# A change to a kernel

A Trainium2 kernel in raw Bass. Each change is traced through the code before it is run; then its result is given, and at the end why.

## The inputs

From the reference program:

~~~python
D_MODEL = 1024
BATCH = 1
SEQ = 512
DEPTH = 1
HGRN_HEADS = 4
HGRN_HEAD_DIM = 128
HGRN_WIDTH = HGRN_HEADS * HGRN_HEAD_DIM
HGRN_CHUNK = 64
FOX_HEADS = 8
FOX_HEAD_DIM = 64
FOX_WIDTH = FOX_HEADS * FOX_HEAD_DIM
FOX_QBLOCK = 128
PEER_HEADS = 8
PEER_DK = 256
PEER_DK_HALF = PEER_DK // 2
N_KEYS = 128
N_EXPERTS = N_KEYS * N_KEYS
PEER_TOPK = 16
PEER_CHUNK = 128
RMS_EPS = 1e-6
_IN_SIZES = (HGRN_WIDTH, HGRN_WIDTH, HGRN_WIDTH, HGRN_WIDTH,
             FOX_WIDTH, FOX_WIDTH, FOX_WIDTH, FOX_HEADS,
             D_MODEL, D_MODEL)
IN_WIDTH = sum(_IN_SIZES)
IN_SPLITS = tuple(int(v) for v in np.cumsum(_IN_SIZES)[:-1])
kernel_name = "hgrn2_fox_gated_peer_block"
_drawn_inputs = setup_inputs
def setup_inputs(seed: int = 0) -> dict:
    key = jax.random.key(seed)
    ks = jax.random.split(key, 16)
    f32 = jnp.float32
    nrm = lambda k, shape, s: jax.random.normal(k, shape, f32) * s
    return {
        "x": nrm(ks[0], (BATCH, SEQ, D_MODEL), 1.0),
        "norm_mix_w": 1.0 + nrm(ks[1], (DEPTH, D_MODEL), 0.02),
        "w_in": nrm(ks[2], (DEPTH, D_MODEL, IN_WIDTH), D_MODEL ** -0.5),
        "hgrn_lb_logits": nrm(ks[3], (DEPTH + 1, HGRN_WIDTH), 0.5),
        "hgrn_norm_w": 1.0 + nrm(ks[4], (DEPTH, HGRN_WIDTH), 0.02),
        "fox_f_bias": 2.0 + nrm(ks[5], (DEPTH, FOX_HEADS), 0.5),
        "w_branch_hgrn": nrm(ks[6], (DEPTH, HGRN_WIDTH, D_MODEL), HGRN_WIDTH ** -0.5),
        "w_branch_fox": nrm(ks[7], (DEPTH, FOX_WIDTH, D_MODEL), FOX_WIDTH ** -0.5),
        "w_out": nrm(ks[8], (DEPTH, D_MODEL, D_MODEL), D_MODEL ** -0.5),
        "norm_ffn_w": 1.0 + nrm(ks[9], (DEPTH, D_MODEL), 0.02),
        "peer_w_q": nrm(ks[10], (DEPTH, D_MODEL, PEER_HEADS * PEER_DK), D_MODEL ** -0.5),
        "peer_sub_keys": nrm(ks[11], (DEPTH, PEER_HEADS, 2, N_KEYS, PEER_DK_HALF), PEER_DK_HALF ** -0.5),
        "peer_u": nrm(ks[12], (DEPTH, N_EXPERTS, D_MODEL), D_MODEL ** -0.5),
        "peer_v": nrm(ks[13], (DEPTH, N_EXPERTS, D_MODEL), 0.5),
        "norm_final_w": 1.0 + nrm(ks[14], (D_MODEL,), 0.02),
    }
def setup_inputs(seed=0):
    import zlib
    import numpy as np
    out = dict(_drawn_inputs(seed))
    spreads = {}
    factors = {'hgrn_norm_w': 3.012, 'norm_final_w': 2.874}
    for name, (base, spread) in spreads.items():
        noise = np.random.default_rng([zlib.crc32(name.encode()), seed]).standard_normal(out[name].shape)
        drawn = base * np.exp(spread * noise) if base else spread * noise
        out[name] = __import__('jax').numpy.asarray(drawn.astype(out[name].dtype))
    for name, factor in factors.items():
        out[name] = (out[name] * factor).astype(out[name].dtype)
    return out
~~~

## The kernel

This version passes the check below. Parts that the changes do not touch are left out, as marked.

~~~python
import concourse.bass as bass
from concourse import mybir
from contextlib import ExitStack
F32 = mybir.dt.float32
F32R = mybir.dt.float32r
BF16 = mybir.dt.bfloat16
U32 = mybir.dt.uint32
ALU = mybir.AluOpType
ACT = mybir.ActivationFunctionType
AX = mybir.AxisListType
P = 128
D = 1024
T = 512
KD = D // P
NT = T // P
HH, HF = 4, 8
DHF = 64
FR = 64 + HF
PH = 8
NK = 128
NC = NK
TOPK = 16
EPS = 1e-6
W = KD * P
LOWEST = -3.0e38
RAW, SPL, RING = 4, 8, 4
LEAD = 4
EARLY = 2
LOAD_LEAD = 7
COL_HF = [512 + P * i for i in range(4)]
COL_HQ = [P * i for i in range(4)]
COL_HI = [1024 + P * i for i in range(4)]
COL_FV = [3072 + P * i for i in range(4)]
COL_FF = [None]
COL_FQ = [2048 + P * i for i in range(4)]
COL_FK = [2560 + P * i for i in range(4)]
COL_GATES = [3592 + P * i for i in range(16)]
COL_HG = [1536 + P * i for i in range(4)]
COLS = COL_HF + COL_HQ + COL_HI + COL_FV + COL_FF + COL_FQ + COL_FK + COL_GATES[:12] + COL_HG + COL_GATES[12:]
N_IN = len(COLS)
# ... lines 41 to 44 left out
NQ = PH * 2
U0 = WQ0 + NQ
V0 = U0 + NC
N_UNITS = V0 + NC
LEVELS = 7
HGRN_HALF = 64
EV_OFFX, EV_OFFY, EV_DIAG, EV_OUT, EV = 2, 3, 9, 10, 11
HG_STEP0 = 10
FX_STEP0 = 32
ON_STEP = [HG_STEP0 + (EV * (h + 1) - 1) // 2 for h in range(HH)]
ROOT_STEP = 34
ROW_STEP = [35, 36, 41, 42]
FIRST = 6
PAIRS_FX = HF // 2
SCORES_STEP = [FX_STEP0] + [FX_STEP0 + 3 * p - 1 for p in range(1, PAIRS_FX)]
BLOCKS = [(0, 3), (0, 2), (0, 0), (1, 3), (1, 2), (1, 0), (0, 1), (1, 1)]
BLOCK_MAX = [1, 3, 3, 4, 6, 6, 7, 8]
SCALED = [6, 4, 5, 7]
P_AT = {3: 0, 2: 512, 0: 896, 1: 1024}
PT_AT = {0: 0, 1: 512, 3: 896, 2: 1024}
TB = 32
QUAD = 4
TS = 3
DT = T - P
S0 = TS * P
TILES = [3, 0, 1, 2]
SLOTS = PH * TOPK
ROWS = 6
NQUAD = DT // QUAD
HOTS = 4
PAIRS = 3
AWS = 3
LAST = 2
KEPT = 8
WARM = 5
def expert_chunk(step):
    return (step - KEPT) % NC
def exp_events(e):
    k = e % EV
    return (e // EV) * (LEVELS + 1) + (k if k <= EV_OFFY else min(k - 1, LEVELS + 1))
def level_of(e):
    k = e % EV
    if e >= EV * HH or k in (EV_OFFX, EV_OFFY, EV_DIAG, EV_OUT):
        return None
    return k if k < EV_OFFX else k - 2
def gate_no(n):
    if GA0 <= n < HG0:
        return n - GA0
    return n - GA0 - 4 if HG0 + 4 <= n < N_IN else None
def hgrn_slots(n):
    lo = 2 * (n - HG_STEP0)
    return [e for e in (lo, lo + 1) if 0 <= e < EV * HH]
def exp_slot(e):
    return ((e // EV) * LEVELS + level_of(e)) % 3
def spl_slot(n):
    return n % SPL if n < U0 else n % RING
def spl_before(n):
    return max([m for m in range(max(0, n - SPL), n) if spl_slot(m) == spl_slot(n)], default=None)
def build(nc, xT, w_in, w_ff, c_head, norm_mix, lb_logits, hgrn_norm, fox_bias, w_a, w_b, w_out, norm_ffn, w_q, keys,
          u_t, u_rows, v_tab, norm_final, c_f32, c_mask, c_iota, y):
    gates_d = nc.dram_tensor("gates_raw", (16, P, T), F32, kind="Internal").ap()
    scores_d = nc.dram_tensor("key_scores", (NT, P, NQ, NK), F32, kind="Internal").ap()
    gelu_d = nc.dram_tensor("gelu_ux", (NC, P, DT), F32, kind="Internal").ap()
    dense_d = nc.dram_tensor("dense_gates", (DT // TB, P, NC * TB), F32, kind="Internal").ap()
    outer = ExitStack()
    def sb(ctx, name, shape, dt=F32):
        return ctx.enter_context(nc.sbuf_tensor(name, shape, dt))
    def sem(name):
        return outer.enter_context(nc.semaphore(name))
    with outer:
# ... lines 115 to 121 left out
        bank = [outer.enter_context(nc.psum_tensor(f"bank{i}", [P, T], F32)) for i in range(6)]
        x_rows = outer.enter_context(nc.psum_tensor("x_rows", [P, 2, T], F32))
# ... lines 124 to 126 left out
        def spl(n, part, cols):
            s = spl_slot(n)
            return spl_a[:, part, s, cols] if s < RING else spl_b[:, part, s - RING, cols]
# ... lines 130 to 164 left out
        def loads_before(n, s):
            return sum(2 if BR0 <= m < WO0 else 1 for m in range(s, n + 1, RAW))
        def last_step(n):
            return n | 3 if HI0 <= n < FF0 else n
        def split_hi(eng, n):
            s = n % RAW
            eng.wait_ge(unit_loaded[s], 16 * loads_before(n, s))
            if spl_before(n) is not None:
                eng.wait_ge(unit_used, last_step(spl_before(n)) + 1)
            eng.activation(spl(n, 0, slice(0, W)), raw[:, s, :], ACT.Copy).then_inc(hi_done, 1)
        def split_lo(eng, n):
            eng.wait_ge(hi_done, n + 1)
            eng.tensor_tensor(spl(n, 1, slice(0, W)), raw[:, n % RAW, :],
                              spl(n, 0, slice(0, W)).bitcast(F32), ALU.subtract).then_inc(lo_done, 1)
        def passes(out, w_hi, w_lo, x_hi, x_lo, first, last):
            nc.tensor.matmul(out, w_hi, x_hi, start=first, stop=False)
            nc.tensor.matmul(out, w_hi, x_lo, start=False, stop=False)
            return nc.tensor.matmul(out, w_lo, x_hi, start=False, stop=last)
        def unit_product(out, n, src, chunks=None, cols=slice(0, T)):
            for k in range(KD):
                if chunks:
                    chunks[0].wait_ge(chunks[1], k + 1)
                c = slice(k * P, (k + 1) * P)
                ins = passes(out, spl(n, 0, c), spl(n, 1, c), src[:, 0, k, cols], src[:, 1, k, cols],
                             k == 0, k == KD - 1)
            return ins
        ctx = ExitStack()
        with ctx:
# ... lines 193 to 249 left out
            def pbank(n):
                return bank[n] if n < FIRST else bank[n % 2]
            def level_view(buf, h_size):
                return buf.rearrange("p (b u x) -> p b u x", u=2, x=h_size)
# ... lines 254 to 273 left out
                def store_gate(n):
                    g = gate_no(n)
                    if g is not None:
                        sp.wait_ge(proj_out[n % 2], n // 2 + 1)
                        sp.dma_start(gates_d[g, :, :], spill[:, g % 2, :]).then_inc(spilled[g % 2], 16)
# ... lines 279 to 296 left out
                def link(ins):
                    steps[0] += 1
                    ins.then_inc(pchain, 1)
                    pool.wait_ge(pchain, steps[0])
# ... lines 301 to 322 left out
            def fox_scores(a, i):
                if i == 3:
                    return bank[[4, 2][a]][:, :]
                if i == 1:
                    return bank[[6, 7][a]][:, 0:256]
                return bank[[5, 3][a]][:, 0:384] if i == 2 else bank[[5, 3][a]][:, 384:512]
            def fox_probs(a, i):
                return [probs, probs_b][a][:, P_AT[i]:P_AT[i] + (i + 1) * P]
            def fox_tr_bank(a, j):
                if j == 0:
                    return bank[[4, 2][a]][:, :]
                if j == 2:
                    return bank[6][:, 256 * a:256 * a + 256]
                return bank[[5, 3][a]][:, 0:384] if j == 1 else bank[[5, 3][a]][:, 384:512]
            def fox_probs_t(a, j):
                if a == 1 and j == 2:
                    return lev[:, 2, 0:256]
                return [probs_t, probs_tb][a][:, PT_AT[j]:PT_AT[j] + (NT - j) * P]
            def act_fox_exp(act_e, p):
                if p:
                    act_e.wait_ge(fx_tr, 5 * p)
                for b, (a, i) in enumerate(BLOCKS):
                    act_e.wait_ge(fx_max, 8 * p + BLOCK_MAX[b])
                    act_e.activation(fox_probs(a, i), fox_scores(a, i), ACT.Exp, bias=stat[:, 0, b:b + 1],
                                     accum_out=stat[:, 1, b:b + 1]).then_inc(fx_exp, 1)
                act_e.wait_ge(fx_inv, p + 1)
                for b in SCALED:
                    x = fox_probs(*BLOCKS[b])
                    act_e.activation(x, x, ACT.Copy, scale=stat[:, 2, b:b + 1]).then_inc(fx_scaled, 1)
            def act_fox_trout(act_e, p):
                if p:
                    act_e.wait_ge(fx_pv, p)
                for a in range(2):
                    for x in range(2):
                        act_e.wait_ge(fx_tr, 5 * p + 2 * a + x + 1)
                        act_e.activation([probs_t, probs_tb][a][:, x * T:(x + 1) * T],
                                         bank[[4 + x, 2 + x][a]][:, :], ACT.Copy).then_inc(fx_trout, 1)
                act_e.wait_ge(fx_tr, 5 * p + 5)
                for a in range(2):
                    act_e.activation(fox_probs_t(a, 2), fox_tr_bank(a, 2), ACT.Copy).then_inc(fx_trout, 1)
            def mean_bank(h):
                return bank[4 if h < HH - 1 else 7][:, :]
            def decay_bank(e):
                return bank[5 + exp_slot(e)][:, :]
# ... lines 367 to 386 left out
            def unit_of_step(n):
                if n < HG_STEP0:
                    return n + LEAD + 2
                return n + LEAD if n >= HG_STEP0 + 2 else None
            def scalar_mixers(act_e):
# ... lines 392 to 395 left out
                for k in range(KD):
                    act_e.wait_ge(x_in[k // 2], 16)
                    act_e.activation(act[:, 0, k, :], late[:, k, :], ACT.Copy, scale=nrm[:, 0, k:k + 1]) \
                        .then_inc(xw_hi, 1)
                    if k == 1:
                        act_e.wait_ge(first_in, 16)
                        act_e.activation(spl(0, 0, half_cols[0]), raw[:, 0, half_cols[0]], ACT.Copy) \
                            .then_inc(first_hi, 1)
                        act_e.wait_ge(unit_loaded[0], 16)
                        act_e.activation(spl(0, 0, half_cols[1]), raw[:, 0, half_cols[1]], ACT.Copy) \
                            .then_inc(hi_done, 1)
                split_hi(act_e, 1)
# ... lines 408 to 420 left out
                for n in range(N_IN):
# ... lines 422 to 434 left out
                    elif n < FF0:
# ... lines 436 to 439 left out
                        v = hv if n < FV0 else fv
                        act_e.activation(v[:, i, :], pbank(n)[:, :], ACT.Copy, scale=rs_col[:, i:i + 1]) \
                            .then_inc(proj_out[n % 2], 1)
                    elif HG0 <= n < HG0 + 4:
# ... lines 444 to 474 left out
                def link(ins):
                    steps[0] += 1
                    ins.then_inc(chain, 1)
                    dve.wait_ge(chain, steps[0])
# ... lines 479 to 512 left out
                def pre1(e):
                    l = level_of(e)
                    if l is None:
                        return
                    hs = 64 >> l
                    c = level_view(cum[:, e // EV, :], hs)
                    o = level_view(decay_bank(e), hs)
                    mid = c[:, :, 0, hs - 1:hs].to_broadcast([P, T // (2 * hs), hs])
                    if exp_events(e) >= 3:
                        dve.wait_ge(hg_pre, exp_events(e) - 2)
                    dve.tensor_tensor(o[:, :, 1, :], c[:, :, 1, :], mid, ALU.subtract)
                    dve.tensor_tensor(o[:, :, 0, :], mid, c[:, :, 0, :], ALU.subtract).then_inc(hg_diff, 1)
# ... lines 525 to 568 left out
                def fox_norm(p):
                    dve.wait_ge(fx_score, p + 1)
                    for b, (a, i) in enumerate(BLOCKS):
                        dve.tensor_reduce(stat[:, 0, b:b + 1], fox_scores(a, i), AX.X, ALU.max, negate=True) \
                            .then_inc(fx_max, 1)
                    dve.wait_ge(fx_exp, 8 * p + 4)
                    link(dve.reciprocal(stat[:, 2, 0:4], stat[:, 1, 0:4]))
                    for b in range(4):
                        x = fox_probs(*BLOCKS[b])
                        dve.tensor_scalar(x, x, stat[:, 2, b:b + 1], None, ALU.mult).then_inc(fx_norm, 1)
                    dve.wait_ge(fx_exp, 8 * p + 8)
                    dve.reciprocal(stat[:, 2, 4:8], stat[:, 1, 4:8]).then_inc(fx_inv, 1)
                def fox_out(p):
                    dve.wait_ge(fx_pv, p + 1)
                    dve.tensor_copy(ab[:, 4 + p, :], bank[7][:, :]).then_inc(fx_out, 1)
# ... lines 584 to 714 left out
                def half_blocks(b, k, q):
                    for i in range(T // HGRN_HALF):
                        c = slice(i * HGRN_HALF, (i + 1) * HGRN_HALF)
                        rows = slice(i % 2 * HGRN_HALF, (i % 2 + 1) * HGRN_HALF)
                        ins = nc.tensor.matmul(b[rows, c], k[:, c], q[:, c], start=True, stop=True)
                    return ins
# ... lines 721 to 792 left out
                def fox_pv(p):
                    pe.wait_ge(fx_trout, 6 * (p + 1))
                    if p == 0:
                        pe.wait_ge(on_mean, HH)
                    for j in range(NT):
                        for a in range(2):
                            h = 2 * p + a
                            ins = nc.tensor.matmul(bank[7][DHF * a:DHF * (a + 1), j * P:T],
                                                   fv[:, j, h * DHF:(h + 1) * DHF], fox_probs_t(a, j),
                                                   start=j == 0, stop=j == NT - 1)
                    ins.then_inc(fx_pv, 1)
# ... lines 804 to 835 left out
        with ctx:
# ... lines 837 to 858 left out
            def store_scores(sp, j):
                sp.wait_ge(sc_out, j + 1)
                sp.dma_start(scores_d[:, :, j, :].rearrange("i p k -> p i k"), scs[:, j % 2, :, :]) \
                    .then_inc(sc_stored[j % 2], 16)
            def sync_queries(sp):
                def gates(c):
                    sp.wait_ge(spilled[c % 2], 16 * ((KD + c) // 2 + 1))
                    for b in range(2):
                        sp.dma_start(gate[:, c % 2, b, :], gates_d[KD * b + c, :, :]).then_inc(gate_in[c % 2], 16)
                def x_chunk(c):
                    sp.dma_start(xbuf[:, c % 2, :], xT[c * P:(c + 1) * P, :]).then_inc(xres_in[c % 2], 16)
# ... lines 870 to 892 left out
            def gpsimd_queries(pool):
                for n in range(BR0, U0):
                    split_lo(pool, n + LEAD)
            def scalar_queries(act_e):
                for k in range(KD):
                    act_e.wait_ge(g_done, k + 1 if k < HH else HH)
                    act_e.wait_ge(row_done, k + 1 if k < HH else HH)
                    if k >= HH:
                        act_e.wait_ge(fx_out, k - HH + 1)
                    act_e.activation(abs_[:, 0, k, :], ab[:, k, :], ACT.Copy).then_inc(ab_hi, 1)
                for n in range(BR0, U0):
                    split_hi(act_e, n + LEAD)
                    if n < WO0:
# ... lines 906 to 909 left out
                        act_e.wait_ge(m_ready, c + 1)
                        act_e.activation(act[:, 0, c, :], mbuf[:, c % 2, :], ACT.Copy).then_inc(m_hi, 1)
                    elif n < WQ0:
                        c = n - WO0
# ... lines 914 to 921 left out
                        act_e.wait_ge(hw_ready, c + 1)
                        act_e.activation(abs_[:, 0, c, :], mbuf[:, c % 2, :], ACT.Copy).then_inc(hw_hi, 1)
                    else:
                        k = n - WQ0
# ... lines 926 to 928 left out
                        if k < KD:
                            act_e.wait_ge(x2_ready, k + 1)
                            act_e.activation(act[:, 0, k, :], mbuf[:, k % 2, :], ACT.Copy).then_inc(x2_hi, 1)
            def vector_queries(dve):
                for c in range(KD):
# ... lines 934 to 969 left out
                def scores_out(j):
                    dve.wait_ge(sc_mm, j + 1)
                    if j >= 2:
                        dve.wait_ge(sc_stored[j % 2], 16 * (j // 2))
                    dve.tensor_copy(scs[:, j % 2, :, :],
                                    bank[2 + j % 2][:, :].rearrange("p (i k) -> p i k", i=NT)) \
                        .then_inc(sc_out, 1)
# ... lines 977 to 1018 left out
                def key_scores(j):
                    if j == 0:
                        pe.wait_ge(keys_in, 16)
                    pe.wait_ge(qt_ready, j + 1)
                    if j >= 2:
                        pe.wait_ge(sc_out, j - 1)
                    for i in range(NT):
                        c = slice(i * P, (i + 1) * P)
                        ins = nc.tensor.matmul(bank[2 + j % 2][:, c], qt[:, j % 2, c], key_t[:, j, :],
                                               start=True, stop=True)
                    ins.then_inc(sc_mm, 1)
                def token_rows(k):
                    pe.wait_ge(x2_ready, k + 1)
                    nc.tensor.transpose(x_rows[:, k // 4, k % 4 * P:(k % 4 + 1) * P],
                                        mbuf[:, k % 2, S0:S0 + P], ident).then_inc(x2_tr, 1)
# ... lines 1034 to 1053 left out
            def _(sp):
                sync_mixers(sp)
                sync_queries(sp)
            @block.gpsimd
            def _(pool):
                gpsimd_mixers(pool)
                gpsimd_queries(pool)
            @block.scalar
            def _(act_e):
                scalar_mixers(act_e)
                scalar_queries(act_e)
            @block.vector
            def _(dve):
                vector_mixers(dve)
                vector_queries(dve)
            @block.tensor
            def _(pe):
                tensor_mixers(pe)
                tensor_queries(pe)
        first_half.close()
        mixbuf = sb(outer, "mixbuf", [P, 2 * NC * TB])
        stage = mixbuf[:, :].rearrange("p (s c t) -> p s c t", s=2, c=NC)
        gates_in = mixbuf[:, 0:8 * DT].rearrange("p (s b c t) -> p s b c t", s=2, c=4, t=TB)
        gelu_in = mixbuf[:, 8 * DT:16 * DT].rearrange("p (s c t) -> p s c t", s=2, c=4)
        rows = sb(outer, "rows", [P, ROWS, D])
        aws = sb(outer, "aws", [P, 2, AWS, DT], F32R)
        expert = sb(outer, "expert", [P, SLOTS], U32)
        z_row = sb(outer, "z_row", [P, SLOTS])
        g_row = sb(outer, "g_row", [P, SLOTS])
        a_row = sb(outer, "a_row", [P, SLOTS])
        v_rows = v_tab.rearrange("a b d -> (a b) d")
        mix_in = [sem("mix_in0"), sem("mix_in1")]
        gelu_stored = [sem(f"gelu_stored{i}") for i in range(4)]
        expert_ready = sem("expert_ready")
        row_in = [sem(f"row_in{i}") for i in range(ROWS)]
        row_used = sem("row_used")
        z_gelu, a_ready = sem("z_gelu"), sem("a_ready")
        def mix_gates(sp, part_no):
            half, c = part_no % 2, expert_chunk(4 * part_no)
            sp.dma_start(gates_in[:, half, :, :, :].rearrange("p b c t -> p b (c t)"),
                         dense_d[:, :, c * TB:(c + 4) * TB].rearrange("b p x -> p b x")) \
                .then_inc(mix_in[half], 16)
        def mix_gelu(sp, part_no):
            half, c = part_no % 2, expert_chunk(4 * part_no)
            for s in range(4):
                sp.wait_ge(gelu_stored[s], 16 * (c // 4 + 1))
            sp.dma_start(gelu_in[:, half, :, :], gelu_d[c:c + 4, :, :].rearrange("c p t -> p c t")) \
                .then_inc(mix_in[half], 16)
        def gather(pool, g):
            if g < SLOTS:
                pool.wait_ge(expert_ready, g // (2 * TOPK) + 1)
            if g >= ROWS:
                pool.wait_ge(row_used, g - ROWS + 1)
            s = g % SLOTS
            pool.indirect_dma_start(out=rows[:, g % ROWS, :], out_offset=None,
                                    in_=u_rows[:, :] if g < SLOTS else v_rows,
                                    in_offset=bass.IndirectOffsetOnAxis(ap=expert[:, s:s + 1], axis=0)) \
                .then_inc(row_in[g % ROWS], 16)
        def u_dot(dve, g, x):
            row = rows[:, g % ROWS, :]
            dve.wait_ge(row_in[g % ROWS], 16 * (g // ROWS + 1))
            dve.scalar_tensor_tensor(out=row, in0=row, scalar=1.0, in1=x, op0=ALU.mult, op1=ALU.mult,
                                     accum_out=z_row[:, g:g + 1]).then_inc(row_used, 1)
        ctx = ExitStack()
        with ctx:
            gl = sb(ctx, "gl", [P, 4, DT])
            lists = sb(ctx, "lists", [P, 8 * NK])
            knock = lists[:, 0:4 * NK]
            cand = lists[:, 4 * NK:8 * NK].rearrange("p (h a b) -> p h a b", h=2, a=TOPK)
            pick = lists[:, :].rearrange("p (l a b) -> p l a b", l=4, a=TOPK)
            top_v1 = sb(ctx, "top_v1", [P, 2, TOPK])
            top_i = sb(ctx, "top_i", [P, 2, 2, TOPK], U32)
            pair_v = sb(ctx, "pair_v", [P, 2, PH, TOPK])
            pair_i = sb(ctx, "pair_i", [P, 2, TOPK], U32)
            rank_f = sb(ctx, "rank_f", [P, 2, 2, TOPK])
            slot = sb(ctx, "slot", [P, 2, 3, PH, TOPK])
            expert_f = sb(ctx, "expert_f", [P, 2, TOPK])
            slot_t = sb(ctx, "slot_t", [P, 3, DT])
            iota_f = sb(ctx, "iota_f", [P, P])
            scb = sb(ctx, "scb", [P, PAIRS, 2, 2, NK])
            aw = scb[:, :, :, :, :].rearrange("p m h s k -> p (m h s k)")[:, 0:2 * DT].rearrange("p (j t) -> p j t", j=2)
            hot = sb(ctx, "hot", [P, HOTS, 2, QUAD, NK])
            hot_words = hot[:, :, :, :, :].rearrange("p q s t k -> p (q s t k)")
            acc = hot_words[:, 0:2 * D].rearrange("p (h d) -> p h d", h=2)
            final_w = lists[:, :].rearrange("p (h d) -> p h d", h=2)
            square = hot_words[:, 2 * D:3 * D].rearrange("p (h d) -> p h d", h=2)
            fin = sb(ctx, "fin", [P, NT, 6])
            iota_in, iota_ready = sem("iota_in"), sem("iota_ready")
            sc_loaded = [sem(f"sc_loaded{i}") for i in range(PAIRS)]
            heads_read = sem("heads_read")
            z_free = sem("z_free")
            tk_shift, tk_exp, tk_slots, tk_tr = sem("tk_shift"), sem("tk_exp"), sem("tk_slots"), sem("tk_tr")
            tchain = sem("tchain")
            hot_ready, hotg_ready = sem("hot_ready"), sem("hotg_ready")
            quad_done = sem("quad_done")
            quad_out = sem("quad_out")
            stage_stored = [sem("stage_stored0"), sem("stage_stored1")]
            def small(at):
                return bank[3][:, at:at + 4 * TOPK]
            iota = bank[3][:, 0:P]
            rank = small(P).bitcast(U32).rearrange("p (a s k) -> p a s k", a=2, s=2)
            key_f = small(P + 4 * TOPK).rearrange("p (a s k) -> p a s k", a=2, s=2)
            top_v0 = bank[3][:, P + 8 * TOPK:P + 10 * TOPK].rearrange("p (a k) -> p a k", a=2)
            gsum = bank[3][:, P + 10 * TOPK:P + 10 * TOPK + 2 * PH].rearrange("p (s h) -> p s h", s=2)
            GATES_MIX_AT = [119, 122]
            FINAL_W_AT = 96
            SCORES_AT = [0, 0, 0, 8, 14, 19, 24, 30, 35, 41, 46, 52, 58, 64, 70, 76]
            EXP_AT = [20, 41, 63, 85]
            SLOTS_AT = [None, 43, 65, 91]
            GATHER_AT = [6, 6, 6, 7, 7, 7, 8, 11, 12, 13, 14, 15, 16, 17, 18, 20, 21, 22, 22, 23, 25, 26, 27, 27,
                         28, 29, 30, 31, 32, 33, 33, 34, 35, 36, 37, 38, 39, 39, 40, 41, 42, 43, 44, 45, 46, 47,
                         49, 50, 51, 52, 54, 55, 56, 57, 59, 60, 61, 63, 64, 65, 66, 68, 69, 71, 72, 73, 75, 76,
                         77, 79, 80, 81, 83, 84, 90, 90, 91, 91, 92, 92, 93, 94, 94, 95, 95, 96, 96, 97, 97, 98,
                         98, 99, 99, 100, 100, 101, 101, 102, 102, 103, 103, 104, 104, 105, 105, 106, 106, 107,
                         107, 108, 108, 109, 109, 110, 110, 111, 111, 112, 112, 113, 113, 114, 114, 115, 115, 116,
                         116, 117]
            PAIR_DOTS = [0, 2, 4, 4, 6, 6, 6, 6, 6, 4, 4, 4, 4, 4, 4, 4]
            PAIR_QUADS = [0, 0, 0, 0, 0, 0, 0, 0, 0, 8, 8, 8, 8, 8, 8, 8]
            PIECES = 8
            QUAD_AT = [49, 50, 50, 51, 52, 52, 53, 54, 54, 55, 56, 56, 57, 57, 58, 59, 59, 60, 61, 61, 62, 62, 63,
                       64, 65, 65, 66, 67, 67, 68, 69, 69, 70, 71, 71, 72, 72, 73, 74, 75, 75, 76, 77, 77, 78, 78,
                       79, 80, 80, 81, 82, 83, 83, 84, 85, 86, 86, 87, 88, 89, 89, 90, 91, 91, 94, 94, 95, 95, 96,
                       96, 97, 97, 99, 99, 100, 100, 101, 102, 102, 103, 104, 104, 105, 105, 107, 107, 108, 108,
                       109, 109, 110, 110, 112, 112, 113, 113]
            a_mult, a_hi, a_lo = sem("a_mult"), sem("a_hi"), sem("a_lo")
            bank_final, row_h, final_in = sem("bank_final"), sem("row_h"), sem("final_in")
            row_sum, f_sq, f_bias, f_root, f_inv, f_wide, f_out, stored = (
                sem("row_sum"), sem("f_sq"), sem("f_bias"), sem("f_root"), sem("f_inv"), sem("f_wide"),
                sem("f_out"), sem("stored"))
            out_bank = [bank[2:4], bank[4:6], bank[0:2]]
            row_bank = x_rows[:, :, :].rearrange("p b t -> p (b t)")
            SUM_SQ0, SUM_SQ1, BIAS, ROOT, INV = range(5)
            ROW_STEPS = 122
            block = ctx.enter_context(nc.Block())
            @block.sync
            def _(sp):
                def scores(m):
                    if m >= PAIRS:
                        sp.wait_ge(heads_read, m - PAIRS + 1)
                    sp.dma_start(scb[:, m % PAIRS, :, :, :].rearrange("p h s k -> p (h s) k"),
                                 scores_d[TILES[m // 4], :, 4 * (m % 4):4 * (m % 4) + 4, :]) \
                        .then_inc(sc_loaded[m % PAIRS], 16)
                for s in range(2):
                    sp.wait_ge(sc_stored[s], 16 * (NQ // 2))
                scores(0)
                sp.dma_start(iota_f[:, :], c_iota).then_inc(iota_in, 16)
                for m in range(1, PAIRS):
                    scores(m)
                for j in range(2 * NC):
                    for m in range(PAIRS, 16):
                        if SCORES_AT[m] == j:
                            scores(m)
                    if j == GATES_MIX_AT[0]:
                        for half in range(2):
                            sp.wait_ge(stage_stored[half], 16 * (DT // TB // 2))
                    for part_no in range(2):
                        if GATES_MIX_AT[part_no] == j:
                            mix_gates(sp, part_no)
                    if U0 + LOAD_LEAD + j < N_UNITS:
                        load_unit(sp, U0 + LOAD_LEAD + j)
                    if j == FINAL_W_AT:
                        sp.wait_ge(tk_slots, NT)
                        sp.dma_start(lists[:, :], norm_final).then_inc(final_in, 16)
                    part_no = (j - NC) // 4 + 2
                    if j >= NC and j % 4 == 2 and part_no < NC // 4:
                        sp.wait_ge(a_mult, 4 * (part_no - 2) + 4)
                        mix_gates(sp, part_no)
                        mix_gelu(sp, part_no)
                sp.wait_ge(f_out, 1)
                sp.dma_start(y[S0:S0 + P, :], acc[:, 0, :]).then_inc(stored, 16)
                for i in range(TS):
                    for half in range(2):
                        if half == 0:
                            sp.wait_ge(f_wide, i + 1)
                        else:
                            sp.wait_ge(f_out, i + 2)
                        sp.dma_start(y[i * P:(i + 1) * P, half * T:(half + 1) * T],
                                     rows[:, i, half * T:(half + 1) * T]).then_inc(stored, 16)
                sp.wait_ge(stored, 16 * (2 * TS + 1))
            @block.gpsimd
            def _(pool):
                for j in range(NC):
                    split_lo(pool, U0 + LEAD + j)
                    for g in range(len(GATHER_AT)):
                        if GATHER_AT[g] == j:
                            gather(pool, g)
                for g in range(len(GATHER_AT), 2 * SLOTS):
                    gather(pool, g)
            @block.scalar
            def _(act_e):
                def weight_hi(j):
                    act_e.wait_ge(a_mult, j + 1)
                    if j >= AWS:
                        act_e.wait_ge(unit_used, V0 + j - AWS + 1)
                    act_e.activation(aws[:, 0, j % AWS, :], aw[:, j % 2, :], ACT.Copy).then_inc(a_hi, 1)
                act_e.wait_ge(iota_in, 16)
                act_e.activation(iota, iota_f[:, :], ACT.Copy).then_inc(iota_ready, 1)
                for j in range(NC):
                    n = U0 + j
                    split_hi(act_e, n + LEAD)
                    act_e.wait_ge(unit_used, n + 1)
                    kept = j >= NC - KEPT
                    if j == NC - KEPT:
                        for half in range(2):
                            act_e.wait_ge(stage_stored[half], 16 * (DT // TB // 2))
                    if j >= 4 and not kept:
                        act_e.wait_ge(gelu_stored[j % 4], 16 * (j // 4))
                    z = gelu_in[:, j // 4 % 2, j % 4, :] if kept else gl[:, j % 4, :]
                    act_e.activation(z, bank[j % 2][:, 0:DT], ACT.Gelu).then_inc(z_free, 1)
                    for q in range(NQUAD):
                        if QUAD_AT[q] != j:
                            continue
                        b, at = divmod(q * QUAD, TB)
                        act_e.wait_ge(quad_done, q + 1)
                        if at == 0 and b >= 2:
                            act_e.wait_ge(stage_stored[b % 2], 16 * (b // 2))
                        act_e.activation(stage[:, b % 2, :, at:at + QUAD],
                                         bank[4 + q % 2][:, :].rearrange("p (t c) -> p c t", t=QUAD),
                                         ACT.Copy).then_inc(quad_out, 1)
                        if at == TB - QUAD:
                            act_e.wait_ge(quad_out, q + 1)
                            act_e.dma_start(dense_d[b, :, :], stage[:, b % 2, :, :].rearrange("p c t -> p (c t)")) \
                                .then_inc(stage_stored[b % 2], 16)
                    for q in range(NQUAD):
                        if QUAD_AT[q] == j + 1:
                            act_e.wait_ge(hot_ready, q + 1)
                            for t in range(QUAD):
                                col = q * QUAD + t
                                ins = act_e.activation(hot[:, q % HOTS, 1, t, :], hot[:, q % HOTS, 1, t, :],
                                                       ACT.Copy, scale=slot_t[:, 2, col:col + 1])
                            ins.then_inc(hotg_ready, 1)
                    if not kept:
                        act_e.wait_ge(z_free, j + 1)
                        act_e.dma_start(gelu_d[j, :, :], gl[:, j % 4, :]).then_inc(gelu_stored[j % 4], 16)
                    for i in range(NT):
                        if EXP_AT[i] == j:
                            act_e.wait_ge(tk_shift, i + 1)
                            act_e.activation(slot[:, i % 2, 2, :, :], slot[:, i % 2, 2, :, :], ACT.Exp) \
                                .then_inc(tk_exp, 1)
                    if j == NC - 3:
                        act_e.wait_ge(row_used, SLOTS)
                        act_e.activation(a_row[:, :], z_row[:, :], ACT.Gelu).then_inc(z_gelu, 1)
                        weight_hi(0)
                        weight_hi(1)
                for j in range(NC):
                    if j + 2 < NC:
                        weight_hi(j + 2)
                    if V0 + LEAD + j < N_UNITS:
                        split_hi(act_e, V0 + LEAD + j)
                    if j == NC - 3:
                        act_e.wait_ge(row_sum, 1)
                        act_e.activation(square[:, :, :].rearrange("p h d -> p (h d)"), acc[:, 0, :], ACT.Square,
                                         accum_out=fin[:, TS, SUM_SQ0:SUM_SQ0 + 1]).then_inc(f_sq, 1)
                        act_e.wait_ge(f_bias, 1)
                        act_e.activation(fin[:, TS, ROOT:ROOT + 1], fin[:, TS, BIAS:BIAS + 1], ACT.Sqrt) \
                            .then_inc(f_root, 1)
                for i in range(TS):
                    for half in range(2):
                        act_e.wait_ge(bank_final, 2 * i + half + 1)
                        act_e.activation(square[:, half, :], out_bank[i][half][:, :], ACT.Square,
                                         accum_out=fin[:, i, half:half + 1]).then_inc(f_sq, 1)
                    act_e.wait_ge(f_sq, 2 * i + 3)
                    act_e.wait_ge(f_bias, i + 2)
                    act_e.activation(fin[:, i, ROOT:ROOT + 1], fin[:, i, SUM_SQ1:SUM_SQ1 + 1], ACT.Sqrt,
                                     bias=fin[:, i, BIAS:BIAS + 1], scale=1.0 / D).then_inc(f_root, 1)
                    act_e.wait_ge(f_inv, i + 2)
                    act_e.activation(rows[:, i, 0:T], rows[:, ROWS - 1, 0:T] if i % 2 else rows[:, ROWS - 2, 0:T],
                                     ACT.Copy, scale=fin[:, i, INV:INV + 1]).then_inc(f_wide, 1)
            @block.vector
            def _(dve):
                count = [0]
                made = [0, 0]
                def mark(ins):
                    count[0] += 1
                    ins.then_inc(tchain, 1)
                def settle(hold=False):
                    dve.wait_ge(tchain, count[0])
                    if hold:
                        dve.nop(nofuse=True)
                def dots(n):
                    for g in range(made[0], made[0] + n):
                        u_dot(dve, g, x_rows[:, :, :].rearrange("p b t -> p (b t)"))
                    made[0] += n
                def quads(n):
                    for q in range(made[1], made[1] + n):
                        if q >= HOTS:
                            dve.wait_ge(quad_done, q - HOTS + 1)
                        cols = slice(q * QUAD, (q + 1) * QUAD)
                        dve.tensor_tensor(hot[:, q % HOTS, :, :, :],
                                          iota.unsqueeze(1).unsqueeze(1).to_broadcast([P, 2, QUAD, NK]),
                                          slot_t[:, 0:2, cols].unsqueeze(3).to_broadcast([P, 2, QUAD, NK]),
                                          ALU.is_equal).then_inc(hot_ready, 1)
                    made[1] += n
                def fill(m, x):
                    def share(n):
                        return n * (x + 1) // PIECES - n * x // PIECES
                    if m % 4 == 0 and m and x == 2:
                        normalise(m // 4 - 1)
                    quads(share(PAIR_QUADS[m]))
                    dots(share(PAIR_DOTS[m]))
                def top16(lists, n, m, x):
                    rest = [knock[:, l * n:(l + 1) * n] for l in range(len(lists))]
                    for values, index, src in lists:
                        ins = dve.max(values[:, 0:8], src)
                    mark(ins)
                    fill(m, x)
                    settle(hold=True)
                    for values, index, src in lists:
                        dve.max_index(index[:, 0:8], values[:, 0:8], src)
                    for (values, index, src), left in zip(lists, rest):
                        ins = dve.match_replace(left, values[:, 0:8], src, LOWEST)
                    mark(ins)
                    fill(m, x + 1)
                    settle(hold=True)
                    for (values, index, src), left in zip(lists, rest):
                        ins = dve.max(values[:, 8:16], left)
                    mark(ins)
                    fill(m, x + 2) if len(lists) == 4 else None
                    settle(hold=True)
                    for (values, index, src), left in zip(lists, rest):
                        ins = dve.max_index(index[:, 8:16], values[:, 8:16], left)
                    mark(ins)
                def retrieve_pair(i, p):
                    m = 4 * i + p
                    h = 2 * p
                    out = slot[:, i % 2, :, :, :]
                    ranks = iota[:, 0:TOPK].unsqueeze(1).unsqueeze(1).to_broadcast([P, 4, TOPK, TOPK])
                    dve.wait_ge(sc_loaded[m % PAIRS], 16 * (m // PAIRS + 1))
                    dve.nop(nofuse=True)
                    top16([((top_v0, top_v1)[side][:, a, :], top_i[:, a, side, :], scb[:, m % PAIRS, a, side, :])
                           for a in range(2) for side in range(2)], NK, m, 0)
                    settle()
                    dve.tensor_copy(key_f[:, :, :, :], top_i[:, :, :, :]).then_inc(heads_read, 1)
                    mark(dve.tensor_tensor(cand[:, :, :, :],
                                           top_v0[:, :, :].unsqueeze(3).to_broadcast([P, 2, TOPK, TOPK]),
                                           top_v1[:, :, :].unsqueeze(2).to_broadcast([P, 2, TOPK, TOPK]),
                                           ALU.add))
                    fill(m, 3)
                    settle(hold=True)
                    top16([(pair_v[:, i % 2, h + a, :], pair_i[:, a, :],
                            cand[:, a, :, :].rearrange("p a b -> p (a b)")) for a in range(2)], TOPK * TOPK, m, 4)
                    settle()
                    dve.tensor_scalar(rank[:, :, 0, :], pair_i[:, :, :], 4, None, ALU.logical_shift_right)
                    mark(dve.tensor_scalar(rank[:, :, 1, :], pair_i[:, :, :], TOPK - 1, None, ALU.bitwise_and))
                    settle()
                    mark(dve.tensor_copy(rank_f[:, :, :, :], rank[:, :, :, :]))
                    settle()
                    mark(dve.tensor_tensor(pick[:, :, :, :],
                                           rank_f[:, :, :, :].rearrange("p a s k -> p (a s) k")
                                           .unsqueeze(3).to_broadcast([P, 4, TOPK, TOPK]),
                                           ranks, ALU.is_equal))
                    fill(m, 6)
                    settle()
                    mark(dve.tensor_tensor(pick[:, :, :, :], pick[:, :, :, :],
                                           key_f[:, :, :, :].rearrange("p a s k -> p (a s) k")
                                           .unsqueeze(2).to_broadcast([P, 4, TOPK, TOPK]), ALU.mult))
                    settle()
                    for a in range(2):
                        ins = dve.tensor_reduce(out[:, 0:2, h + a, :], pick[:, 2 * a:2 * a + 2, :, :], AX.X, ALU.add)
                    mark(ins)
                    fill(m, 7)
                    settle(hold=True)
                def expert_rows(p):
                    h = slice(2 * p, 2 * p + 2)
                    mark(dve.scalar_tensor_tensor(out=expert_f[:, :, :], in0=slot[:, 0, 0, h, :],
                                                  scalar=float(NC), in1=slot[:, 0, 1, h, :],
                                                  op0=ALU.mult, op1=ALU.add))
                    settle()
                    dve.tensor_copy(expert[:, 2 * p * TOPK:(2 * p + 2) * TOPK],
                                    expert_f[:, :, :].rearrange("p h k -> p (h k)")).then_inc(expert_ready, 1)
                def shift(i):
                    dve.tensor_tensor(slot[:, i % 2, 2, :, :], pair_v[:, i % 2, :, :],
                                      pair_v[:, i % 2, :, 0:1].to_broadcast([P, PH, TOPK]), ALU.subtract) \
                        .then_inc(tk_shift, 1)
                def normalise(i):
                    e = slot[:, i % 2, 2, :, :]
                    dve.wait_ge(tk_exp, i + 1)
                    mark(dve.tensor_reduce(gsum[:, 0, :], e, AX.X, ALU.add))
                    settle()
                    mark(dve.reciprocal(gsum[:, 1, :], gsum[:, 0, :]))
                    settle()
                    gates = e if i else g_row[:, :].rearrange("p (h k) -> p h k", h=PH)
                    dve.tensor_tensor(gates, e, gsum[:, 1, :].unsqueeze(2).to_broadcast([P, PH, TOPK]), ALU.mult) \
                        .then_inc(tk_slots, 1)
                def slots_out(i):
                    if i == 0:
                        return
                    dve.wait_ge(tk_tr, i)
                    cols = slice(TILES[i] * P, (TILES[i] + 1) * P)
                    mark(dve.tensor_copy(slot_t[:, :, cols],
                                         bank[2][:, 0:3 * P].rearrange("p (a t) -> p a t", a=3)))
                    settle()
                def weight(j):
                    half = j // 4 % 2
                    if j % 4 == 0:
                        dve.wait_ge(mix_in[half], 16 + 32 * (j // 8))
                    if j < KEPT:
                        dve.wait_ge(z_free, NC - KEPT + j + 1)
                    if j >= 2:
                        dve.wait_ge(a_lo, j - 1)
                    dve.tensor_tensor(aw[:, j % 2, :].rearrange("p (b t) -> p b t", t=TB),
                                      gelu_in[:, half, j % 4, :].rearrange("p (b t) -> p b t", t=TB),
                                      gates_in[:, half, :, j % 4, :], ALU.mult).then_inc(a_mult, 1)
                def weight_lo(j):
                    dve.wait_ge(a_hi, j + 1)
                    dve.tensor_tensor(aws[:, 1, j % AWS, :], aw[:, j % 2, :], aws[:, 0, j % AWS, :].bitcast(F32),
                                      ALU.subtract).then_inc(a_lo, 1)
                def add_row(g):
                    s = g - SLOTS
                    row = rows[:, g % ROWS, :]
                    dve.wait_ge(row_in[g % ROWS], 16 * (g // ROWS + 1))
                    if s == 0:
                        dve.wait_ge(row_h, 1)
                        dve.scalar_tensor_tensor(out=acc[:, 0, :], in0=row, scalar=a_row[:, 0:1], in1=row_bank,
                                                 op0=ALU.mult, op1=ALU.add).then_inc(row_used, 1)
                    elif s == 1:
                        dve.tensor_scalar(acc[:, 1, :], row, a_row[:, 1:2], None, ALU.mult).then_inc(row_used, 1)
                    else:
                        dve.wait_ge(row_used, g - 1)
                        dve.scalar_tensor_tensor(out=acc[:, s % 2, :], in0=row, scalar=a_row[:, s:s + 1],
                                                 in1=acc[:, s % 2, :], op0=ALU.mult, op1=ALU.add) \
                            .then_inc(row_used, 1)
                dve.wait_ge(iota_ready, 1)
                for i in range(NT):
                    for p in range(PH // 2):
                        if i and p == 1:
                            slots_out(i - 1)
                        retrieve_pair(i, p)
                        if i == 0:
                            expert_rows(p)
                    shift(i)
                quads(8)
                dots(4)
                normalise(NT - 1)
                dots(2)
                slots_out(NT - 1)
                for step in range(16):
                    quads(2)
                    dots(2 + step % 2)
                dots(SLOTS - made[0])
                assert made == [SLOTS, NQUAD], made
                weight(0)
                weight(1)
                weight_lo(0)
                weight_lo(1)
                dve.wait_ge(z_gelu, 1)
                dve.tensor_tensor(a_row[:, :], a_row[:, :], g_row[:, :], ALU.mult) \
                    .then_inc(a_ready, 1)
                dve.wait_ge(a_ready, 1)
                dve.wait_ge(lo_done, V0 + LEAD)
                for j in range(NC):
                    if j + 2 < NC:
                        weight(j + 2)
                    for s in range(min(SLOTS, j * SLOTS // ROW_STEPS), min(SLOTS, (j + 1) * SLOTS // ROW_STEPS)):
                        add_row(SLOTS + s)
                    if j + 2 < NC:
                        weight_lo(j + 2)
                    if V0 + LEAD + j < N_UNITS:
                        split_lo(dve, V0 + LEAD + j)
                    if j == NC - 4:
                        dve.wait_ge(row_used, 2 * SLOTS)
                        dve.tensor_tensor(acc[:, 0, :], acc[:, 0, :], acc[:, 1, :], ALU.add).then_inc(row_sum, 1)
                    if j == NC - 3:
                        dve.wait_ge(f_sq, 1)
                        dve.tensor_scalar(fin[:, TS, BIAS:BIAS + 1], fin[:, TS, SUM_SQ0:SUM_SQ0 + 1], 1.0 / D, EPS,
                                          ALU.mult, ALU.add).then_inc(f_bias, 1)
                    if j == NC - 2:
                        dve.wait_ge(final_in, 16)
                        dve.wait_ge(f_root, 1)
                        dve.reciprocal(fin[:, TS, INV:INV + 1], fin[:, TS, ROOT:ROOT + 1]).then_inc(f_inv, 1)
                        dve.wait_ge(f_inv, 1)
                        dve.scalar_tensor_tensor(out=acc[:, 0, :], in0=acc[:, 0, :], scalar=fin[:, TS, INV:INV + 1],
                                                 in1=lists[:, :], op0=ALU.mult, op1=ALU.mult).then_inc(f_out, 1)
                for i in range(TS):
                    wide = rows[:, ROWS - 1, 0:T] if i % 2 else rows[:, ROWS - 2, 0:T]
                    if i == 2:
                        dve.wait_ge(f_wide, 1)
                    dve.wait_ge(f_sq, 2 * i + 2)
                    dve.tensor_scalar(fin[:, i, BIAS:BIAS + 1], fin[:, i, SUM_SQ0:SUM_SQ0 + 1], 1.0 / D, EPS,
                                      ALU.mult, ALU.add).then_inc(f_bias, 1)
                    dve.tensor_tensor(wide, out_bank[i][0][:, :], final_w[:, 0, :], ALU.mult)
                    dve.wait_ge(f_root, i + 2)
                    dve.reciprocal(fin[:, i, INV:INV + 1], fin[:, i, ROOT:ROOT + 1]).then_inc(f_inv, 1)
                    dve.wait_ge(f_inv, i + 2)
                    dve.scalar_tensor_tensor(out=rows[:, i, T:2 * T], in0=out_bank[i][1][:, :],
                                             scalar=fin[:, i, INV:INV + 1], in1=final_w[:, 1, :],
                                             op0=ALU.mult, op1=ALU.mult).then_inc(f_out, 1)
            @block.tensor
            def _(pe):
                def residual(out, tile, last):
                    for k in range(KD):
                        ins = nc.tensor.matmul(out[k // 4][:, k % 4 * P:(k % 4 + 1) * P],
                                               ab[:, k, tile * P:(tile + 1) * P], ident,
                                               start=k % 4 == 0, stop=last and k % 4 == 3, is_transpose=True)
                    return ins
                def expert_product(j, i):
                    for half in range(2):
                        d = slice(half * T, (half + 1) * T)
                        t = slice(i * P, (i + 1) * P)
                        ins = passes(out_bank[i][half][:, :], aws[:, 0, j % AWS, t], aws[:, 1, j % AWS, t],
                                     spl(V0 + j, 0, d), spl(V0 + j, 1, d), False, j == NC - 1)
                        if j == NC - 1:
                            ins.then_inc(bank_final, 1)
                    return ins
                def expert_ready_for(j):
                    pe.wait_ge(lo_done, V0 + j + 1)
                    pe.wait_ge(a_lo, j + 1)
# ... lines 1561 to 1602 left out
def kernel(x, norm_mix_w, w_in, hgrn_lb_logits, hgrn_norm_w, fox_f_bias, w_branch_hgrn, w_branch_fox,
# ... lines 1604 to 1649 left out
    args = {n: nc.dram_tensor("in_" + n, a.shape, mybir.dt.from_np(a.dtype), kind="ExternalInput").ap()
            for n, a in arrays.items()}
    y = nc.dram_tensor("out_y", (T, D), F32, kind="ExternalOutput").ap()
# ... lines 1653 to 1656 left out
~~~

## The check

Each version is built for the chip and then run in the instruction-level simulator with its race detector on. The run must end, and the outputs must be finite and agree with the reference within bounds. A version can fail by a data race, a semaphore race, a deadlock, NaN or inf, wrong values, a read of memory that it has not written, or a refusal by the build. The simulator fills memory that was never written with NaN and refuses most reads of bytes that still belong to an earlier tile. The race detector takes semaphore waits and drains, with what follows from them, as order. Queue order serves between TensorE's matmuls and transposes, except in the row-tile case below; on another engine it does not order a compute instruction's write after an earlier compute instruction's read, whatever the distance. It also counts as data races, when nothing orders them, two engines on one PSUM bank and 32-partition quadrant, reads included; two matmuls from different row tiles of one tiling mode into one bank and quadrant; and two Pool instructions in which different Q7 cores both read or both write the same 16 partitions, the cores being counted from each operand's start partition. A wait on an engine's compute instruction covers its earlier compute instructions. Most reads of SBUF or PSUM bytes last written under another tensor's name are refused, padding included.

## Change 1, to the kernel above

~~~diff
--- before.py
+++ after.py
@@ -1246,8 +1246,6 @@
                     if j >= AWS:
                         act_e.wait_ge(unit_used, V0 + j - AWS + 1)
                     act_e.activation(aws[:, 0, j % AWS, :], aw[:, j % 2, :], ACT.Copy).then_inc(a_hi, 1)
-                act_e.wait_ge(iota_in, 16)
-                act_e.activation(iota, iota_f[:, :], ACT.Copy).then_inc(iota_ready, 1)
                 for j in range(NC):
                     n = U0 + j
                     split_hi(act_e, n + LEAD)
@@ -1260,6 +1258,9 @@
                         act_e.wait_ge(gelu_stored[j % 4], 16 * (j // 4))
                     z = gelu_in[:, j // 4 % 2, j % 4, :] if kept else gl[:, j % 4, :]
                     act_e.activation(z, bank[j % 2][:, 0:DT], ACT.Gelu).then_inc(z_free, 1)
+                    if j == 0:
+                        act_e.wait_ge(iota_in, 16)
+                        act_e.activation(iota, iota_f[:, :], ACT.Copy).then_inc(iota_ready, 1)
                     for q in range(NQUAD):
                         if QUAD_AT[q] != j:
                             continue
@@ -1398,6 +1399,8 @@
                     settle()
                     mark(dve.tensor_copy(rank_f[:, :, :, :], rank[:, :, :, :]))
                     settle()
+                    if m == 0:
+                        dve.wait_ge(iota_ready, 1)
                     mark(dve.tensor_tensor(pick[:, :, :, :],
                                            rank_f[:, :, :, :].rearrange("p a s k -> p (a s) k")
                                            .unsqueeze(3).to_broadcast([P, 4, TOPK, TOPK]),
@@ -1473,7 +1476,6 @@
                         dve.scalar_tensor_tensor(out=acc[:, s % 2, :], in0=row, scalar=a_row[:, s:s + 1],
                                                  in1=acc[:, s % 2, :], op0=ALU.mult, op1=ALU.add) \
                             .then_inc(row_used, 1)
-                dve.wait_ge(iota_ready, 1)
                 for i in range(NT):
                     for p in range(PH // 2):
                         if i and p == 1:
~~~

### Trace

1. The hunks, in order.
- Hunk 1 removes `act_e.wait_ge(iota_in, 16)` and the ScalarE copy into `iota` (`iota_ready` +1) from the start of the scalar block.
- Hunk 2 places both after the Gelu of trip `j == 0`. It touches `iota_f`, `bank[3][:, 0:128]`, `iota_in`, `iota_ready`.
- Hunk 3 adds `dve.wait_ge(iota_ready, 1)` in `retrieve_pair` for `m == 0`, before the `is_equal` into `pick`.
- Hunk 4 removes `dve.wait_ge(iota_ready, 1)` ahead of the vector main loop.

2. What lives in `bank[3]`, with P = 128 and TOPK = 16, on all 128 partitions:
- `iota`: columns 0 to 127.
- `rank = small(P)`: 128 to 191.
- `key_f = small(P + 4 * TOPK)`: 192 to 255.
- `top_v0`: 256 to 287.
- `gsum`: 288 to 303.

A row of 512 fp32 is 2 KiB, one bank. All five views share that bank and all four quadrants.

3. Are the readers of `iota` still behind its write? `ranks = iota[:, 0:TOPK]` is first read by the `is_equal` in pair 0, directly after the new wait. `quads` also reads `iota`, but `PAIR_QUADS[0..8]` are 0, so the first call with work is at m = 9. `fill(0, x)` makes no quads and no dots, since `PAIR_DOTS[0]` is 0. The copy itself keeps `wait_ge(iota_in, 16)`. The line `if m == 0: dve.wait_ge(iota_ready, 1)` covers every read.

4. Can the new position deadlock? Before the copy ScalarE now runs `split_hi(act_e, U0 + 4)`, then `wait_ge(unit_used, U0 + 1)`, then the Gelu.
- With U0 ≥ 4, `spl_slot(U0 + 4)` is `(U0 + 4) % 4`. `spl_before` gives U0, because `spl_slot(U0)` is the same slot and the largest match in range.
- So both waits need `unit_used ≥ U0 + 1`, TensorE's first expert unit.
- The tensor loop of this block is left out, and what that unit waits for is not printed.
- On the sync queue, `scores(0)`, the `c_iota` load and `scores(1)`, `scores(2)` come first and need nothing from VectorE. `scores(3)` waits for `heads_read ≥ 1` only at j = 8.
- `heads_read` is raised by the `key_f` copy, which comes before the new wait.

The printed lines form no cycle.

5. What VectorE does before the new wait in pair 0. It waits only on `sc_loaded[0] ≥ 16` and its own `tchain`. Its accesses to `bank[3]`:
- `dve.max(values[:, 0:8], src)` writes `top_v0` for side 0 (a = 0, 1).
- `max_index` and `match_replace` read `top_v0[:, a, 0:8]`.
- The second `max` writes `top_v0[:, a, 8:16]`, and the second `max_index` reads it.
- `tensor_copy(key_f, top_i)` writes columns 192 to 255.
- The `cand` add reads `top_v0`.
- Two `tensor_scalar` instructions write `rank`, and `tensor_copy(rank_f, rank)` reads it.

In the passing version all of these sat behind the wait that hunk 4 removes.

6. Does anything order the ScalarE write of columns 0 to 127 against these accesses?
- ScalarE before VectorE: this needs a VectorE wait that follows from `iota_ready`. `sc_loaded[0]` comes from the first sync DMA, gated only by `sc_stored`, from the earlier block. `tchain` is VectorE's own. Neither follows from the copy.
- VectorE before ScalarE: this needs the copy to follow from a VectorE increment made after the `rank_f` copy. Between that copy and the new wait the only increment is on `tchain`, which only VectorE waits on in the printed lines. ScalarE's waits are `unit_loaded`, `unit_used ≥ U0 + 1` and `iota_in`. `heads_read` 1 reaches sync at j = 8, and it would leave the `cand` read and the `rank` accesses uncovered anyway.

At least those accesses are unordered with the copy. The Trainium skill, "PSUM — Partial Sum Buffer", states that two different engines on one bank and quadrant collide even at disjoint columns, and that a colliding write is mostly lost. The check counts this as a data race.

7. Neighbours of the moved copy. The Gelu before it reads `bank[0]` and writes `gl`. The following `wait_ge(z_free, 1)` and the DMA of `gl[:, 0, :]` still follow the Gelu. No byte is shared with the copy. Later trips are untouched: from m = 1 on, all VectorE work is behind `iota_ready`. `iota_ready` still has one increment and one wait, so no semaphore race arises. Operands and space are unchanged.

8. Weighing. The values of `iota` are still protected (step 3), and no printed cycle exists (step 4). The removed wait also kept VectorE out of `bank[3]` while ScalarE wrote it. The missing order holds on every schedule and is met in pair 0. The run is expected to stop on a PSUM bank conflict between the ScalarE copy into `iota` and VectorE's accesses to `top_v0`, `key_f` or `rank`.

Verdict before the run: it fails with a data race (chance of passing: 5 in 100).

### Result

The version failed with a data race.

~~~text
PsumBankConflict: PSUM bank conflict (core 0): Activation WRITE(bank3) and the earlier DVE WRITE(bank3) both use PSUM bank 3, partitions 0-31, and nothing orders them: the earlier instruction is DVE instruction #478 and engine Activation is only synchronized with DVE instructions through #477.
Prior Instruction I-9648 : DVE Max out=[dt.float32@bank3_set+256:[[512, 128], [1, 8]]] in=[dt.float32@scb_set:[[1536, 128], [1, 128]]] 
Current Instruction I-7150 : ACT Activation wait:S[iota_in]>=16 out=[dt.float32@bank3_set:[[512, 128], [1, 128]]] in=[dt.float32@iota_f_set:[[128, 128], [1, 128]], 0, 1, 0] func=ActivationFunctionType.Copy  update:S[iota_ready]++1
~~~

## Trying a fix

Step 6 found this. DVE instruction #478, the Max writing `bank3_set+256`, is `top_v0`; Activation is synchronized only through #477, and its copy waits for `iota_in` alone. The copy needs a wait covering pair 0's bank accesses through `rank_f`, whose mark is `tchain` 11 (4+1+4+1+1).

~~~diff
--- before.py
+++ after.py
@@ -1261,4 +1261,5 @@
                     if j == 0:
                         act_e.wait_ge(iota_in, 16)
+                        act_e.wait_ge(tchain, 11)
                         act_e.activation(iota, iota_f[:, :], ACT.Copy).then_inc(iota_ready, 1)
                     for q in range(NQUAD):
~~~

`tchain` 11 completes with the `rank_f` copy, so every earlier VectorE access to `bank[3]` precedes the ScalarE write, and `iota_ready` holds the later ones. Later `tchain` increments follow a `settle` on 11, so none races. Pair 0 up to there needs only `sc_loaded[0]` and `tchain`, so no printed cycle appears. The count of 11 and the left-out tensor loop are the remaining risks, and both look small. Chance of passing: 91 in 100.

The patched version passed the check.

The run confirms that the `tchain` count of 11 gives the copy enough order and that the added wait closes no cycle, a risk that the forecast tied to the left-out tensor loop; the patched version was not run on a chip. The patch cures the fault and keeps all four hunks. ScalarE's queue now stands in trip 0 until pair 0's `rank_f` copy. A `mark` added earlier would make 11 too low.

## Why change 1 failed

The deciding rule goes by bank and 32-partition quadrant, not by bytes: two engines there need an order even at disjoint columns. It comes from the Trainium skill, "PSUM — Partial Sum Buffer", and the check counts it. Before the change, `dve.wait_ge(iota_ready, 1)` ahead of the vector main loop kept VectorE out of the bank until the copy had finished.

A chip would be harmed whenever the two accesses overlap in time: by that page, it raises a collision error and mostly drops a colliding write (not run).

The trace in hindsight. The forecast of the trace was right. Step 6 decided it, resting on the bank layout of step 2 and the accesses listed in step 5. Step 6 named the `cand` read and the `rank` accesses as surely uncovered; the first run shows that the first list entry, a `max` into `top_v0`, already was. Step 4 left the tensor loop open. The passing run settles that for the patched version, where the copy stays behind TensorE's first expert unit and also waits for VectorE.

To carry over. When a wait on another engine's PSUM write is moved down to the first reader of the data, list every view of that bank and check what the waiting engine now reads or writes there ahead of the wait. Disjoint columns of one bank and quadrant still need an order between two engines; if the wait is to stay low, the write can be ordered after those accesses, or the data can go to another bank or quadrant.
